# A change to a kernel

A Trainium2 kernel in raw Bass. Each change is traced through the code before it is run; then its result is given, and at the end why.

## The inputs

From the reference program:

~~~python
D_MODEL = 1024
BATCH = 1
SEQ = 256
DEPTH = 2
N_MEM = 256
D_MIX = D_MODEL
NSA_HEADS = 8
NSA_KV_HEADS = 2
NSA_GROUP = NSA_HEADS // NSA_KV_HEADS
HEAD_DIM = 64
D_NSA = NSA_HEADS * HEAD_DIM
D_KV = NSA_KV_HEADS * HEAD_DIM
ROT_DIM = HEAD_DIM // 4
ROPE_THETA = 500000.0
CMP_BLOCK = 32
CMP_STRIDE = 16
CMP_HIDDEN = 256
SEL_BLOCK = 64
SEL_TOPN = 16
WINDOW = 512
Q_BLOCK = 128
D_CONV = D_MIX // 4
CONV_WIDTH = 31
D_POOL = D_MIX // 4
POOL_WINDOWS = (2, 4, 8, 16)
POOL_GROUP = D_POOL // len(POOL_WINDOWS)
IN_SPLITS = (D_NSA,) + (D_KV,) * 6 + (3 * NSA_HEADS, D_CONV, D_CONV, D_POOL)
IN_OFFSETS = tuple(int(v) for v in np.cumsum(IN_SPLITS)[:-1])
D_IN = sum(IN_SPLITS)
XA_HEADS = 4
XA_HEAD_DIM = D_MODEL // XA_HEADS
PEER_HEADS = 8
PEER_KEYS = 128
PEER_EXPERTS = PEER_KEYS ** 2
PEER_QDIM = 256
PEER_HALF = PEER_QDIM // 2
PEER_TOPK = 16
TOKEN_CHUNK = 128
EPS = 1e-6
NEG = -1e30
FORCE = 1e4
kernel_name = 'hymba_style_nsa_conv_pool_peer_block'
~~~

The reference program's inputs, by name, type and shape:

~~~text
x: float32 [1, 256, 1024]
mem: float32 [1, 256, 1024]
positions: int32 [1, 256]
norm_mix_g: float32 [2, 1024]
w_in: float32 [2, 1024, 2072]
cmp_pe: float32 [2, 2, 32, 64]
cmp_w1: float32 [2, 2, 2048, 256]
cmp_w2: float32 [2, 2, 256, 64]
conv_w: float32 [2, 31, 256]
conv_b: float32 [2, 256]
conv_ln_g: float32 [2, 256]
conv_ln_b: float32 [2, 256]
conv_pw_w: float32 [2, 256, 256]
conv_pw_b: float32 [2, 256]
pool_w: float32 [2, 4, 64, 64]
pool_scale: float32 [2, 256]
w_out: float32 [2, 1024, 1024]
norm_xa_g: float32 [2, 1024]
norm_mem_g: float32 [2, 1024]
xa_wq: float32 [2, 1024, 1024]
xa_wkv: float32 [2, 1024, 2048]
xa_wo: float32 [2, 1024, 1024]
norm_ffn_g: float32 [2, 1024]
peer_wq: float32 [2, 1024, 2048]
peer_subkeys: float32 [2, 2, 128, 128]
peer_u: float32 [2, 16384, 1024]
peer_v: float32 [2, 16384, 1024]
final_g: float32 [1024]
~~~

## The kernel

This version passes the check below. Parts that the changes do not touch are left out, as marked.

~~~python
from contextlib import ExitStack
import math
import numpy as np
import concourse.bass as bass
from concourse import mybir
F32 = mybir.dt.float32
I32 = mybir.dt.int32
U32 = mybir.dt.uint32
ALU = mybir.AluOpType
ACT = mybir.ActivationFunctionType
AX = mybir.AxisListType
P = 128
D = 1024
KC = D // P
TILES = 2
S = TILES * P
# ... lines 17 to 29 left out
PAIRS = PH * TOPK
# ... lines 31 to 35 left out
B = 2
NB = PAIRS // B
QUARTER = NB // 4
AHEAD = 5
ROWS = AHEAD * B
# ... lines 41 to 59 left out
BLOCKS = ["ab", "zq", "zk1", "zk2", "ck", "cv", "wo0", "wo1", "xq0", "xq1", "xo0", "xo1", "pq0", "pq1", "pq2", "pq3"]
MEM_BLOCKS = ["mk0", "mk1", "mv0", "mv1"]
WHERE = {n: i for i, n in enumerate(BLOCKS + MEM_BLOCKS)}
STEP_JOBS = {
    "mem_turn": ["MT0", "MT1", "MT2", "MT3"], "mix_norm": ["NT0", "NT1"], "ab": ["AB"], "zq": ["ZQ"], "zk1": ["ZK1"],
    "zk2": ["ZK2"], "branch_gates": ["GT"], "turn_kv": ["KT", "QT", "PM"], "cmp_hidden": ["HID"],
    "cmp_hidden_turn": ["HT"], "cmp_kv": ["KC"],
# ... lines 67 to 71 left out
    "xa_turn": ["XT0", "XT1"], "xa_out": ["XO0", "XO1"], "xo0": ["XW0"], "xo1": ["XW1"],
    "mem_kv0": ["MK0"], "mem_kv1": ["MK1"], "mem_kv2": ["MK2"], "mem_kv3": ["MK3"],
    "mem_kv4": ["MV0"], "mem_kv5": ["MV1"], "mem_kv6": ["MV2"], "mem_kv7": ["MV3"],
    "ffn_norm": ["NF0", "NF1"], "pq0": ["PQ0"], "pq1": ["PQ1"], "pq2": ["PQ2"], "pq3": ["PQ3"],
    "sub_scores0": ["PK0"], "sub_scores1": ["PK1"], "sub_scores2": ["PK2"], "sub_scores3": ["PK3"],
# ... lines 77 to 79 left out
FIRST_JOBS = {"pq0_later": ["PQL"], "sub_scores0_later": ["PKL"]}
JOB_BLOCKS = {"AB": ["ab"], "ZQ": ["zq"], "ZK1": ["zk1"], "ZK2": ["zk2"], "HID": ["ck", "cv"], "WO0": ["wo0"],
              "WO1": ["wo1"], "XQ0": ["xq0"], "XQ1": ["xq1"], "XW0": ["xo0"], "XW1": ["xo1"], "PQ0": ["pq0"],
              "PQ1": ["pq1"], "PQ2": ["pq2"], "PQ3": ["pq3"], "MK0": ["mk0"], "MK2": ["mk1"], "MV0": ["mv0"],
# ... lines 84 to 90 left out
PLAN = ["mix_norm", "zq", "rank1", "rank_more1", "ab", "rank_pairs1", "rank_pairs_more1", "look_up1",
# ... lines 92 to 98 left out
        "xa_scores", "xa_turn", "xa_out", "xo0", "xo1", "ffn_norm", "pq0", "sub_scores0", "rank0", "rank_more0",
        "pq1", "rank_pairs0", "rank_pairs_more0", "sub_scores1", "look_up0", "look_up_more0", "gates0", "pq2",
        "sub_scores2", "pq3", "sub_scores3"]
MEM_PLAN = ["mix_norm", "zq", "rank1", "rank_more1", "ab", "rank_pairs1", "rank_pairs_more1", "look_up1",
            "look_up_more1", "conv_in", "gates1", "zk1", "rank2", "rank_more2", "rank_pairs2", "rank_pairs_more2",
            "look_up2", "look_up_more2", "zk2", "rope", "rank3", "rank_more3", "turn_kv", "rank_pairs3",
            "rank_pairs_more3", "branch_gates", "gates2", "gates3", "look_up3", "look_up_more3", "cmp_in",
            "cmp_hidden", "cmp_hidden_turn", "conv0", "conv1", "cmp_kv", "conv2", "conv3", "cmp_scores",
            "sel_scores", "sel_more", "sel_exps", "cmp_probs", "conv4", "conv5", "cmp_out", "sel_turn", "win_scores",
            "win_more", "win_exps", "conv6", "conv7", "sel_values0", "sel_values1", "sel_out", "conv_norm",
            "win_turn", "conv_act", "win_values0", "win_values1", "win_out", "small_branches", "mix_turn", "wo0",
            "wo1", "xa_norm", "xq0", "xq1", "xa_scores", "xa_turn", "xa_out", "xo0", "xo1", "mem_kv0", "mem_kv1",
            "mem_kv2", "mem_kv3", "mem_kv4", "mem_kv5", "mem_kv6", "mem_kv7", "ffn_norm", "pq0", "sub_scores0",
            "rank0", "rank_more0", "pq1", "rank_pairs0", "rank_pairs_more0", "sub_scores1", "look_up0",
            "look_up_more0", "gates0", "pq2", "sub_scores2", "pq3", "sub_scores3"]
FIRST_PLAN = ["mix_norm", "rope_tables", "zq", "mem_norm", "rope_sin", "ab", "conv_in", "zk1", "conv0", "conv1",
              "mem_turn", "zk2", "conv2", "conv3", "mem_gain", "mem_kv0", "rope", "turn_kv", "cmp_in",
              "branch_gates", "mem_kv1", "conv4", "conv5", "cmp_hidden", "sel_scores", "sel_more", "cmp_hidden_turn",
              "sel_exps", "mem_kv2", "conv6", "conv7", "cmp_kv", "sel_turn", "conv_norm", "cmp_scores", "win_scores",
# ... lines 118 to 128 stand in the diff
             "first_out"]
LENGTH = {"mix_norm": 4, "ab": 4, "zq": 4, "zk1": 4, "zk2": 4, "conv_in": 0, "conv": 2, "rope": 3, "branch_gates": 0,
          "sel_exps": 0, "win_exps": 0, "sel_values": 4, "win_values": 4, "turn_kv": 5, "rank": 3, "rank_more": 2, "rank_pairs": 3, "rank_pairs_more": 3, "look_up": 3, "look_up_more": 3,
          "gates": 2, "first_out": 2, "cmp_in": 6, "cmp_hidden": 6,
          "cmp_hidden_turn": 2, "cmp_kv": 2, "cmp_scores": 4, "sel_scores": 4, "sel_more": 3, "cmp_probs": 3, "cmp_out": 3,
          "sel_turn": 4, "win_scores": 4, "win_more": 3, "sel_out": 2, "conv_norm": 4, "win_turn": 4, "conv_act": 3,
          "win_out": 2, "small_branches": 3, "mix_turn": 2, "wo": 9, "xa_norm": 7, "xq": 8, "xa_scores": 6,
# ... lines 136 to 141 stand in the diff
    for name, length in zip(plan, lengths):
        passed += length
        due = within * passed // sum(lengths)
        vector[name] = due - done
        tensor[name] = max(due - LAG, 0) - max(done - LAG, 0)
        done = due
    scalar = {**vector, "start": 0, plan[0]: vector[plan[0]] + AT_START}
# ... lines 149 to 155 stand in the diff
    TURN_PARTS.append(round((2 * math.pi - sum(TURN_PARTS)) * 2 ** _bits) / 2 ** _bits)
TURN_PARTS.append(2 * math.pi - sum(TURN_PARTS))
ROUNDER = 1.5 * 2 ** 23
SIGNALS = [
    "tile_consts_loaded", "smalls_loaded", "fixed_loaded", "ident_loaded", "mem_loaded", "final_gain_loaded",
    "x_loaded", "x_later_loaded", "out_stored", "mix_gain_loaded", "zq_half_loaded",
    "vector_step", "kv_rope_done", "cmp_in_built", "h_scaled", "cmp_max_taken", "cmp_probs_ready",
    "sel_scored", "win_scored", "o_mixed", "conv_out", "conv_var", "conv_affine", "conv_silu",
    "x_mixed", "x_attended", "norm_var", "norm_rstd", "xs_max", "xs_probs", "experts_ranked", "mem_gained",
    "rope_reduced", "zeroed", "routed",
    "scalar_step", "norm_squares", "norm_std", "x_normed", "z_copied", "gate_exp", "b_exp", "q_turned",
    "k_turned", "v_kept", "pool_kept", "cmp_hidden", "cmp_exp", "cmp_turned", "sel_exp", "sel_turned", "win_exp",
    "win_turned", "pool_mean", "conv_std", "conv_exp", "cat_ready", "xq_ready", "xs_exp", "xs_turned", "xo_ready",
    "pq_ready", "pk_ready", "gate_exps", "mem_turned", "mem_k_ready", "mem_v_ready", "rope_sin",
    "first_routed", "gates_ready", "gates_spread", "h_taken", "dots_done", "slots_free", "mem_g_kept",
    "gelu_done", "diag_done", "mem_g_loaded", "experts_added", "out_ready",
    "final_var", "final_std",
]
def build_program(nc, a):
    with ExitStack() as ctx:
# ... lines 176 to 179 left out
        uv_rows = sb("uv_rows", [P, ROWS, 2, D])
        w_ring = sb("w_ring", [P, RING, KC * BLK])
        zq_kept = sb("zq_kept", [P, KC * BLK // 2])
        mem_k = sb("mem_k", [P, KC, N_MEM])
        mem_v = sb("mem_v", [P, 2, D])
        xs = sb("xs", [P, TILES * D])
        h_t = sb("h_t", [P, KC, P])
# ... lines 187 to 197 left out
        h_scale = sb("h_scale", [P, 1])
# ... lines 199 to 202 left out
        diag = sb("diag", [P, ROWS, HT])
        ident_st = sb("ident_st", [P, HT])
        ident = sb("ident", [P, P])
# ... lines 206 to 208 left out
        fixed = sb("fixed", [P, HEADS + TOPK + HALF + 2 * KC])
# ... lines 210 to 215 left out
        st = sb("st", [P, 96])
# ... lines 217 to 219 left out
        act_b = sb("act_b", [P, AHEAD, B])
        gelu_b = sb("gelu_b", [P, AHEAD, B])
# ... lines 222 to 225 left out
        h_ps = psum("h_ps", [P, D])
# ... lines 227 to 238 left out
        xq_t = area3[:, 0:D].rearrange("p (c t) -> p c t", c=KC)
# ... lines 240 to 246 left out
        cat_t = h_t
        rope_tmp = [area2[:, 1024 + 160 * i:1184 + 160 * i].rearrange("p (h d) -> p h d", h=20) for i in range(4)]
        xo_t = cat_t
        landed = [ctx.enter_context(nc.semaphore(f"rows_landed{j}")) for j in range(ROWS)]
        sems = {n: ctx.enter_context(nc.semaphore(n)) for n in SIGNALS}
# ... lines 252 to 256 left out
        def small(name, lo=0, n=None):
            at, w = SMALL[name]
            return smalls[:, at + lo:at + (w if n is None else lo + n)]
        def tile_const(name, lo=0, n=None):
            at, w = TC[name]
            return tcon[:, at + lo:at + (w if n is None else lo + n)]
        def stage(dense, experts, mem_layer=None, first=False, last=False):
            plan = LAST_PLAN if last else FIRST_PLAN if first else PLAN if mem_layer is None else MEM_PLAN
            turns = {} if first else LAST_TURNS if last else TURNS if mem_layer is None else MEM_TURNS
            if dense is not None:
                layer, tile = dense // TILES, dense % TILES
            own_half = dense is not None and tile == 0
            step_jobs = {**STEP_JOBS, **(TILE0_JOBS if own_half else {}), **(FIRST_JOBS if first else {})}
            jobs = [job for name in plan for job in step_jobs.get(name, ())]
            blocks = [b for job in jobs for b in JOB_BLOCKS.get(job, ())]
            at = {n: i for i, n in enumerate(jobs)}
            places = FIRST_PLACES if first else [i % RING for i in range(len(blocks))]
            place = dict(zip(blocks, places))
            use = {b: places[:i + 1].count(places[i]) for i, b in enumerate(blocks)}
            def held_earlier(name):
                return next((b for b in blocks if place[b] == place[name] and use[b] == use[name] - 1), None)
            last_use = {b: LAST_USE[b] for b in blocks}
            if first:
                last_use["pq0"] = "PQL"
            score_jobs, score_heads, keys, key_chunks = (2, 4, P, 1) if own_half else (4, 2, S, 2)
            loads_smalls = own_half
            etile = experts % TILES if experts is not None else None
            mem_raw, mem_t, mem_g, mem_g_later = (
                uv_rows[:, i, :, :] if i == 0 else uv_rows[:, i, :, :].rearrange("p a (c m) -> p (a c) m", m=N_MEM)
                for i in range(4))
            if not first:
# ... lines 288 to 293 stand in the diff
                return (earlier + k) % ROWS
            def landed_by(k):
                return (served + k) // ROWS * 16 + 16
            def bank_of(job):
                return bank[at[job] % BANKS]
            def wait_filled(eng, job):
                eng.wait_ge(filled[at[job] % BANKS], at[job] // BANKS + 1)
            def wait_drained(eng, job):
                eng.wait_ge(drained[at[job] % BANKS], at[job] // BANKS + 1)
            def drain(ins, job):
                ins.then_inc(drained[at[job] % BANKS], 1)
            def place_rows(name):
                if place[name] < RING:
                    return w_ring[:, place[name], :]
                at_slot = SPARE_SLOT + 2 * (place[name] - RING)
                return uv_rows[:, at_slot:at_slot + 2, :, :].rearrange("p s a n -> p (s a n)")
            def weights(name):
                return place_rows(name).rearrange("p (c n) -> p c n", c=KC)
# ... lines 312 to 328 left out
            def run(eng, name, steps, batch_run):
                b = 0
                for step_name in ["start"] + plan:
                    if step_name in steps:
                        steps[step_name]()
                    n = turns.get(name, {}).get(step_name, 0)
                    if n:
                        batch_run(b, b + n)
                        b += n
                if experts is not None:
                    batch_run(b, NB)
            with nc.Block(no_gpsimd_drain=not last) as block:
                @block.sync
                def _(sp):
# ... lines 343 to 345 left out
                    def block_of(name, lo=0, n=KC * BLK):
                        src_layer = mem_layer if name in MEM_BLOCKS else layer
# ... lines 348 to 360 left out
                    if first:
                        sp.dma_start(xs[:, 0:D], a["x"][:, 0, :]).then_inc(sems["x_loaded"], 16)
                        sp.dma_start(ident[:, :], a["ident"]).then_inc(sems["ident_loaded"], 16)
# ... lines 364 to 374 left out
                    elif loads_smalls:
                        load_kept()
                        load_smalls(0, N_SMALL).then_inc(sems["smalls_loaded"], 16)
                    if dense is not None and not first:
                        load_tile_consts()
                    for i, name in enumerate(blocks):
                        if first and i < 3:
                            continue
                        if mem_layer == 1 and name == "mk0":
# ... lines 384 to 402 left out
                def _(pool):
                    def spread_gate(k, earlier=served):
                        nc.gpsimd.tensor_tensor(diag[:, slot_of(k, earlier), :], ident_st[:, :],
                                                gate[:, k:k + 1].to_broadcast([P, HT]), ALU.mult).then_inc(
                                                    sems["gates_spread"], 1)
# ... lines 408 to 412 left out
                    if first:
                        pool.wait_ge(sems["first_routed"], 1)
                        pool.wait_ge(sems["mem_g_kept"], 16)
                        for k in range(ROWS):
                            if k == 8:
                                pool.wait_ge(sems["first_routed"], 2)
                            for name, job in (("pq1", "PQ1"), ("pq2", "PQ2")):
# ... lines 420 to 423 left out
                        for k in range(ROWS):
                            spread_gate(k)
                        pool.wait_ge(sems["gates_spread"], ROWS)
                    else:
                        for k in range(ROWS, PAIRS):
                            if k % (PAIRS // 4) == 0:
                                pool.wait_ge(sems["gates_ready"], k // (PAIRS // 4))
                            pool.wait_ge(sems["slots_free"], k - ROWS + 1)
                            gather(k)
                            spread_gate(k)
                    if not first and not last:
                        pool.wait_ge(sems["gates_ready"], 4)
                        for k in range(ROWS):
                            pool.wait_ge(sems["slots_free"], PAIRS + k - ROWS + 1)
                            gather(k, served_next)
                            spread_gate(k, served_next)
                        pool.wait_ge(sems["gates_spread"], PAIRS)
                @block.vector
                def _(dve):
# ... lines 443 to 449 stand in the diff
                                                   act_b[:, k // B % AHEAD, k % B:k % B + 1]).then_inc(
# ... lines 451 to 457 stand in the diff
                            for r in range(2):
                                part = xs[r * HT:(r + 1) * HT, etile * D + c * BLK:etile * D + (c + 1) * BLK]
                                v.tensor_tensor(part, part, acc_pe[c * HT:(c + 1) * HT, r * BLK:(r + 1) * BLK],
                                                ALU.add).then_inc(sems["experts_added"], 1)
                        dve.wait_ge(sems["experts_added"], 4)
                    norms = [0]
                    def norm_tail():
                        norms[0] += 1
                        dve.wait_ge(sems["norm_squares"], norms[0])
                        v.tensor_scalar(st[:, 1:2], st[:, 0:1], 1.0 / D, EPS, ALU.mult, ALU.add).then_inc(
                            sems["norm_var"], 1)
                        dve.wait_ge(sems["norm_std"], norms[0])
                        v.reciprocal(st[:, 3:4], st[:, 2:3]).then_inc(sems["norm_rstd"], 1)
                    def gain_rows(jobs2, gain):
                        for i, job in enumerate(jobs2):
                            wait_filled(dve, job)
                            ins = v.tensor_tensor(
                                h_t[:, 4 * i:4 * i + 4, :], bank_of(job)[:, :].rearrange("p (c t) -> p c t", c=4),
# ... lines 476 to 509 left out
                    def start():
                        if experts is not None:
                            experts_start()
                        if first:
# ... lines 514 to 517 left out
                            step.mark(v.tensor_tensor(ident_st[:, :], ident[:, 0:HT], ident[:, HT:P], ALU.add))
                            halves = ident[:, :].rearrange("p (k r i) -> p k r i", k=2, r=2)
# ... lines 520 to 525 left out
                    def mem_gain():
                        dve.wait_ge(sems["mem_turned"], 4)
                        for gained, of in ((mem_g, 0), (mem_g_later, 1)):
                            v.tensor_tensor(gained, mem_t, gain_mem[:, of * KC:(of + 1) * KC].unsqueeze(2).to_broadcast(
                                [P, KC, N_MEM]), ALU.mult).then_inc(sems["mem_gained"], 1)
                    def mix_norm():
# ... lines 532 to 594 left out
                    def cmp_kv():
                        wait_filled(dve, "KC")
                        step.mark(v.tensor_copy(cmp_kt[:, :], bank_of("KC")[:, 0:NC]))
                        ins = v.tensor_tensor(
                            cmp_vb[:, :, :].rearrange("p (k g) d -> p k g d", k=KV_HEADS),
                            bank_of("KC")[:, NC:NC + P].rearrange("p (k d) -> p k d", k=KV_HEADS).unsqueeze(2)
# ... lines 601 to 603 left out
                        drain(ins, "KC")
# ... lines 605 to 702 left out
                    def ffn_norm():
# ... lines 704 to 730 left out
                    def rank_half(groups, part):
                        if part == 1:
                            pass
                        elif groups[0] == 0:
                            dve.wait_ge(sems["pk_ready"], 1)
                        elif first:
# ... lines 737 to 775 left out
                            step(v.tensor_copy(expert_base[:, :], small("first")))
# ... lines 777 to 781 left out
                    def early_pairs():
# ... lines 783 to 792 left out
                        step(v.tensor_copy(expert_base[:, :], small("first")))
# ... lines 794 to 820 left out
                        dve.wait_ge(sems["final_std"], 1)
                        step(v.reciprocal(st[:, 3:4], st[:, 2:3]))
                        v.scalar_tensor_tensor(out=rows, in0=rows, scalar=st[:, 3:4], in1=final_gain,
                                               op0=ALU.mult, op1=ALU.mult).then_inc(sems["out_ready"], 1)
                    taps = [CONV_W * i // 8 for i in range(9)]
                    steps = {
                        "start": start, "rope_tables": rope_tables, "rope_sin": rope_sin, "mem_norm": mem_norm,
                        "mem_gain": mem_gain, "mix_norm": mix_norm, "conv_in": conv_in, "rope": rope, "branch_gates": branch_gates,
                        "cmp_in": cmp_inputs, "cmp_kv": cmp_kv,
                        "sel_scores": lambda: score_pairs("SS", "sel_scored", 0),
                        "sel_more": lambda: score_pairs("SS", "sel_scored", 1),
                        "win_more": lambda: score_pairs("SW", "win_scored", 1), "cmp_scores": cmp_scores,
                        "cmp_probs": cmp_probs, "cmp_out": lambda: branch_out("OC", 0, st[:, 24:32], o_sum),
                        "sel_out": sel_out, "win_scores": win_scores, "win_out": win_out,
                        "conv_norm": conv_norm,
                        "wo0": lambda: add_to_x("WO0", 0, "x_mixed"), "wo1": lambda: add_to_x("WO1", 1, "x_mixed"),
                        "xa_norm": xa_norm, "xa_scores": xa_scores, "xa_turn": xa_probs,
                        "xo0": lambda: add_to_x("XW0", 0, "x_attended"),
# ... lines 839 to 844 stand in the diff
                        steps[f"gates{i}"] = lambda i=i: expert_gates(i)
                        signal = "routed" if i else "first_routed"
                        for part, more in enumerate(("", "_more")):
                            groups, heads = range(4 * i, 4 * i + 4), range(2 * i, 2 * i + 2)
                            if first and i == 0:
                                groups, heads = range(0, 2), range(0, 1)
                            steps[f"rank{more}{i}"] = lambda g=groups, p=part: rank_half(g, p)
                            steps[f"rank_pairs{more}{i}"] = lambda h=heads, p=part: rank_pairs(h, p)
                            steps[f"look_up{more}{i}"] = lambda h=heads, s=signal, p=part: look_up(h, s, p)
                            if first and i == 0:
                                steps[f"rank{more}0_later"] = lambda p=part: rank_half(range(2, 4), p)
                                steps[f"rank_pairs{more}0_later"] = lambda p=part: rank_pairs(range(1, 2), p)
                                steps[f"look_up{more}0_later"] = lambda p=part: look_up(range(1, 2), "first_routed", p)
                    run(dve, "vector", steps, batch_run)
                    if experts is not None:
                        experts_end()
                    if last:
                        dve.wait_ge(sems["norm_squares"], 3)
                        v.scalar_tensor_tensor(out=st[:, 1:2], in0=st[:, 4:5], scalar=D * EPS, in1=st[:, 5:6],
                                               op0=ALU.add, op1=ALU.add).then_inc(sems["final_var"], 1)
                        dve.wait_ge(sems["final_std"], 2)
                        step(v.reciprocal(st[:, 3:4], st[:, 2:3]))
                        for c in range(2):
                            cols = slice(c * BLK, (c + 1) * BLK)
                            rows = xs[:, D + c * BLK:D + (c + 1) * BLK]
                            v.scalar_tensor_tensor(out=rows, in0=rows, scalar=st[:, 3:4], in1=final_gain[:, cols],
                                                   op0=ALU.mult, op1=ALU.mult).then_inc(sems["out_ready"], 1)
                        dve.wait_ge(sems["out_ready"], 3)
                @block.scalar
                def _(act):
                    s = nc.scalar
                    step = Steps(act, sems["scalar_step"])
                    def batch_run(b0, b1):
                        for b in range(b0, b1):
                            if last and b == NB - 1:
                                for k in range(b * B, b * B + B):
                                    at_b = slice(k % B, k % B + 1)
                                    act.wait_ge(sems["dots_done"], k + 1)
                                    s.activation(gelu_b[:, b % AHEAD, at_b], act_b[:, b % AHEAD, at_b],
                                                 ACT.Gelu_apprx_tanh, scale=h_scale[:, 0:1]).then_inc(
                                                     sems["gelu_done"], 1)
                                    act.wait_ge(sems["gelu_done"], b + k % B + 1)
                                    act.wait_ge(sems["gates_spread"], k - ROWS + 1)
# ... lines 888 to 894 stand in the diff
                            act.wait_ge(sems["gelu_done"], b + 1)
                            for k in range(b * B, b * B + B):
                                if k >= ROWS:
                                    act.wait_ge(sems["gates_spread"], k - ROWS + 1)
                                s.activation(diag[:, slot_of(k), :], diag[:, slot_of(k), :], ACT.Copy,
                                             scale=gelu_b[:, b % AHEAD, k % B:k % B + 1]).then_inc(
                                                 sems["diag_done"], 1)
                    norms = [0]
                    def norm(src, out, squares):
                        norms[0] += 1
                        s.activation(squares, src, ACT.Square, accum_out=st[:, 0:1]).then_inc(sems["norm_squares"], 1)
                        act.wait_ge(sems["norm_var"], norms[0])
                        s.activation(st[:, 2:3], st[:, 1:2], ACT.Sqrt).then_inc(sems["norm_std"], 1)
                        act.wait_ge(sems["norm_rstd"], norms[0])
                        s.activation(out, src, ACT.Copy, scale=st[:, 3:4]).then_inc(sems["x_normed"], 1)
                    def sqrt_table():
                        if first:
                            act.wait_ge(sems["zeroed"], 1)
                            s.activation(roots[:, 0:1], zero[:, 0:1], ACT.Sqrt)
                    def tile_norm():
                        norm(xs[:, tile * D:(tile + 1) * D], x_n, x_n)
                    def tile_rstd():
                        norms[0] += 1
# ... lines 918 to 946 left out
                    def mem_turn():
# ... lines 948 to 950 left out
                    def mix_norm():
# ... lines 952 to 959 left out
                    def copy_z(i):
                        if i and experts is not None:
# ... lines 962 to 1050 left out
                    def xa_out():
# ... lines 1052 to 1056 left out
                    def ffn_norm():
# ... lines 1058 to 1077 left out
                    steps = {
                        "first_out": first_out,
                        "start": start, "rope_sin": rope_sin, "mem_norm": mem_norm, "mem_turn": mem_turn,
                        "mix_norm": mix_norm, "conv_in": conv_in, "zq": lambda: copy_z(0),
# ... lines 1082 to 1089 left out
                        "win_exps": lambda: exp_heads("win_scored", "win_exp", 48), "win_turn": win_turn,
                        "conv_norm": conv_norm, "conv_act": conv_act, "small_branches": small_branches,
                        "mix_turn": lambda: copy_bank(cat_t[:, 0:4, :], "OT", "cat_ready", view=c_t(4)),
                        "xa_norm": xa_norm, "xa_scores": xa_scores, "xa_turn": xa_turn, "xa_out": xa_out,
                        "ffn_norm": ffn_norm,
                    }
                    for i in range(2):
                        steps[f"xq{i}"] = lambda i=i: copy_bank(xq_t[:, 4 * i:4 * i + 4, :], f"XQ{i}", "xq_ready",
                                                                view=c_t(4))
                    for i in range(8):
                        steps[f"mem_kv{i}"] = lambda i=i: mem_kv(i)
                    for i in range(4):
                        steps[f"pq{i}"] = lambda i=i: queries(f"PQ{i}", 4 * i, 4)
                        steps[f"gates{i}"] = lambda i=i: gate_exps(i)
                        steps[f"sub_scores{i}"] = lambda i=i: sub_scores(f"PK{i}", 4 * i, 4)
                    if first:
                        steps["pq0"] = lambda: queries("PQ0", 0, 2)
                        steps["pq0_later"] = lambda: queries("PQL", 2, 2)
                        steps["sub_scores0"] = lambda: sub_scores("PK0", 0, 2)
                        steps["sub_scores0_later"] = lambda: sub_scores("PKL", 2, 2)
                    run(act, "scalar", steps, batch_run)
                    if last:
                        for c in range(2):
                            act.wait_ge(sems["experts_added"], 2 * c + 2)
                            s.activation(junk[:, c * BLK:(c + 1) * BLK], xs[:, D + c * BLK:D + (c + 1) * BLK],
                                         ACT.Square, accum_out=st[:, 4 + c:5 + c]).then_inc(sems["norm_squares"], 1)
                        act.wait_ge(sems["final_var"], 2)
                        s.activation(st[:, 2:3], st[:, 1:2], ACT.Sqrt, scale=1.0 / D).then_inc(sems["final_std"], 1)
                @block.tensor
                def _(pe):
                    def batch_run(b0, b1):
                        for k in range(b0 * B, b1 * B):
                            if last and k >= PAIRS - 3 * B and k % B == 0:
                                for _ in range(3):
                                    pe.matmul(bank[0][:, :], ident[:, :], mem_v[:, 0, 0:BLK], start=True, stop=True)
                            pe.wait_ge(sems["diag_done"], k + 1)
                            for c in range(2):
                                for r in range(2):
                                    tok = slice(r * HT, (r + 1) * HT)
                                    mm = pe.matmul(acc_pe[c * HT:(c + 1) * HT, r * BLK:(r + 1) * BLK],
                                                   diag[tok, slot_of(k), :],
                                                   uv_rows[tok, slot_of(k), 1, c * BLK:(c + 1) * BLK], start=(k == 0),
                                                   stop=False, skip_group_check=True)
                            mm.then_inc(sems["slots_free"], 1)
                    def open_job(job):
                        if at[job] >= BANKS:
                            pe.wait_ge(drained[at[job] % BANKS], at[job] // BANKS)
                        return bank_of(job)
                    def close_job(mm, job):
                        mm.then_inc(filled[at[job] % BANKS], 1)
                    def need_weights(name):
                        pe.wait_ge(w_landed[place[name]], 16 * use[name])
                        return weights(name)
                    def turn(job, sources):
                        out = open_job(job)
                        for i, src in enumerate(sources):
                            mm = pe.transpose(out[:, i * P:(i + 1) * P], src, ident[:, :])
# ... lines 1147 to 1157 left out
                    def query_rows():
                        out, later = open_job("ZQ"), weights("zq")
                        kept = zq_kept[:, :].rearrange("p (c n) -> p c n", c=KC // 2)
                        for c in range(KC):
                            if c % 4 == 0:
                                if c:
                                    need_weights("zq")
                                elif own_half:
# ... lines 1166 to 1168 left out
                            w = kept[:, c, :] if c < KC // 2 else later[:, c, :]
                            mm = pe.matmul(out[:, :], h_t[:, c, :], w, start=(c == 0), stop=(c == KC - 1))
                        close_job(mm, "ZQ")
                    def rows_product(job, w, lhs):
                        close_job(product(open_job(job)[:, :], [(lhs[:, c, :], w[:, c, :]) for c in range(KC)]), job)
                    def cols_product(job, w, of=range(4)):
                        out = open_job(job)
                        for o in of:
                            mm = product(out[:, (o - of[0]) * P:(o - of[0] + 1) * P],
                                         [(w[:, c, o * P:(o + 1) * P], h_t[:, c, :]) for c in range(KC)])
                        close_job(mm, job)
                    def mem_turn():
                        for m in range(2):
                            turn_normed([f"MT{2 * m}", f"MT{2 * m + 1}"], mem_raw[:, m, :])
                    def mem_kv(i):
# ... lines 1184 to 1189 left out
                        if i < 4:
                            job = f"MK{i}"
                            out = open_job(job)
                            for n in range(2):
                                o = 2 * k + n
                                mm = product(out[:, n * N_MEM:(n + 1) * N_MEM],
                                             [(w[:, c, o * P:(o + 1) * P], mem_g[:, c, :]) for c in range(KC)])
                        else:
                            job = f"MV{i - 4}"
                            mm = product(open_job(job)[:, :],
                                         [(mem_g[:, c, k * P:(k + 1) * P], w[:, c, :]) for c in range(KC)])
# ... lines 1201 to 1208 left out
                    def keep_warm():
                        pe.wait_ge(sems["ident_loaded"], 16)
                        for _ in range(4):
                            pe.matmul(h_ps[:, 0:P], ident[:, :], ident[:, :], start=True, stop=True)
                    def mix_norm():
# ... lines 1214 to 1219 left out
                    def gate_products():
                        wg = small("wg").rearrange("p (c n) -> p c n", c=KC)
                        if loads_smalls:
                            pe.wait_ge(sems["smalls_loaded"], 16)
                        close_job(product(open_job("GT")[:, 0:24], [(h_t[:, c, :], wg[:, c, :]) for c in range(KC)]),
# ... lines 1225 to 1257 left out
                    def cmp_kv():
                        pe.wait_ge(sems["cmp_hidden"], 1)
                        wait_drained(pe, "HT")
                        out = open_job("KC")
# ... lines 1262 to 1269 left out
                        close_job(mm, "KC")
# ... lines 1271 to 1291 left out
                    def cmp_scores():
                        wait_drained(pe, "KC")
# ... lines 1294 to 1369 left out
                    def xa_out():
# ... lines 1371 to 1373 left out
                        for i in range(2):
                            out = open_job(f"XO{i}")
                            for k in range(4):
                                o = 4 * i + k
                                mm = product(out[:, k * P:(k + 1) * P],
                                             [(mem_v[:, m, o * P:(o + 1) * P], xprobs_t[:, o // 2, m, :])
                                              for m in range(2)])
                            close_job(mm, f"XO{i}")
                    def xo(i):
                        pe.wait_ge(sems["xo_ready"], 2)
                        rows_product(f"XW{i}", need_weights(f"xo{i}"), xo_t)
                    def sub_scores(job, lo, n, copies):
                        subk = small("subk").rearrange("p (e n) -> p e n", e=2)
                        pe.wait_ge(sems["pq_ready"], copies)
                        out = open_job(job)
                        for k in range(n):
                            j = lo + k
# ... lines 1391 to 1402 stand in the diff
                        "zk2": lambda: rows_product("ZK2", need_weights("zk2"), h_t),
                        "branch_gates": gate_products, "turn_kv": turn_kv, "cmp_hidden": cmp_hidden,
                        "cmp_hidden_turn": cmp_hidden_turn,
                        "sel_scores": lambda: scores("SS", 2), "cmp_kv": cmp_kv, "cmp_scores": cmp_scores,
                        "cmp_probs": cmp_probs, "sel_turn": lambda: turn_probs("TS", "sel_exp"), "cmp_out": cmp_out,
                        "win_scores": lambda: scores("SW", 3),
                        "win_turn": lambda: turn_probs("TW", "win_exp"),
                        "conv_norm": conv_norm,
                        "conv_act": conv_act, "small_branches": small_branches, "mix_turn": mix_turn,
                        "xa_norm": lambda: x_turned(["NX0", "NX1"], "x_mixed"), "xa_scores": xa_scores, "xa_turn": xa_turn,
                        "xa_out": xa_out, "ffn_norm": lambda: x_turned(["NF0", "NF1"], "x_attended"),
                    }
                    for i in range(2):
                        steps[f"sel_values{i}"] = lambda i=i: weighted("OS", 0, "sel_turned", i)
                        steps[f"win_values{i}"] = lambda i=i: weighted("OW", 1, "win_turned", i)
                        steps[f"wo{i}"] = lambda i=i: wo(i)
                        steps[f"xq{i}"] = lambda i=i: cols_product(f"XQ{i}", need_weights(f"xq{i}"))
                        steps[f"xo{i}"] = lambda i=i: xo(i)
                    for i in range(8):
                        steps[f"mem_kv{i}"] = lambda i=i: mem_kv(i)
                    for i in range(4):
                        steps[f"pq{i}"] = lambda i=i: cols_product(f"PQ{i}", need_weights(f"pq{i}"))
                        steps[f"sub_scores{i}"] = lambda i=i: sub_scores(f"PK{i}", 4 * i, 4, i + (2 if first else 1))
                    if first:
                        steps["pq0"] = lambda: cols_product("PQ0", need_weights("pq0"), range(0, 2))
                        steps["pq0_later"] = lambda: cols_product("PQL", need_weights("pq0"), range(2, 4))
                        steps["sub_scores0"] = lambda: sub_scores("PK0", 0, 2, 1)
                        steps["sub_scores0_later"] = lambda: sub_scores("PKL", 2, 2, 2)
                    run(pe, "tensor", steps, batch_run)
            nc.gpsimd.sem_clear(range(stage_sems[0], stage_sems[-1] + 1))
            nc.all_engine_barrier(sem_only=True)
        stage(0, None, mem_layer=0, first=True)
        stage(1, 0, mem_layer=1)
# ... lines 1436 to 1466 left out
def kernel(**inputs):
# ... lines 1468 to 1471 left out
    blocks = np.zeros((DEPTH * len(WHERE), P, KC * BLK), np.float32)
# ... lines 1473 to 1506 left out
    fixed = np.concatenate([
        head_mask, np.tile(np.arange(TOPK, dtype=np.float32), (P, 1)), np.tile(freqs, (P, 1)),
        given["norm_mem_g"].reshape(DEPTH, KC, P).transpose(2, 0, 1).reshape(P, DEPTH * KC)], 1)
    arrays = {
# ... lines 1511 to 1514 left out
        "ident": np.eye(P, dtype=np.float32), "fixed": fixed,
# ... lines 1516 to 1525 left out
    args["mem_gained"] = nc.dram_tensor("mem_gained", (P, KC * N_MEM), F32, kind="Internal").ap()
# ... lines 1527 to 1530 left out
~~~

## The check

Each version is built for the chip and then run in the instruction-level simulator with its race detector on. The run must end, and the outputs must be finite and agree with the reference within bounds. A version can fail by a data race, a semaphore race, a deadlock, NaN or inf, wrong values, a read of memory that it has not written, or a refusal by the build. The simulator fills memory that was never written with NaN and refuses most reads of bytes that still belong to an earlier tile.

## Change 1, to the kernel above

~~~diff
--- before.py
+++ after.py
@@ -118,11 +118,11 @@
               "win_more", "win_exps", "mem_kv3", "cmp_probs", "conv_act", "sel_values0", "sel_values1", "cmp_out",
               "win_turn", "sel_out", "win_values0", "win_values1", "win_out", "small_branches", "mix_turn", "wo0",
               "wo1", "mem_kv4", "xa_norm", "mem_kv5", "xq0", "xq1", "xa_scores", "mem_kv6", "xa_turn", "mem_kv7",
-              "xa_out", "xo0", "xo1", "keep_warm", "ffn_norm", "pq0", "sub_scores0", "rank0", "early_pairs",
-              "rank_more0", "rank_pairs0", "rank_pairs_more0", "look_up0", "look_up_more0", "pq0_later", "pq1",
-              "sub_scores0_later", "rank0_later", "rank_more0_later", "rank_pairs0_later", "rank_pairs_more0_later",
-              "look_up0_later", "look_up_more0_later", "pq2", "gates0", "sub_scores1", "pq3", "sub_scores2",
-              "sub_scores3"]
+              "xa_out", "xo0", "xo1", "keep_warm", "ffn_norm", "pq0", "sub_scores0", "h_turn", "rank0",
+              "early_pairs", "rank_more0", "rank_pairs0", "rank_pairs_more0", "look_up0", "look_up_more0",
+              "pq0_later", "pq1", "sub_scores0_later", "rank0_later", "rank_more0_later", "rank_pairs0_later",
+              "rank_pairs_more0_later", "look_up0_later", "look_up_more0_later", "early_dots0", "pq2", "gates0",
+              "early_dots1", "early_dots2", "sub_scores1", "pq3", "sub_scores2", "sub_scores3"]
 LAST_PLAN = ["rank1", "rank_more1", "rank_pairs1", "rank_pairs_more1", "gates1", "look_up1", "look_up_more1",
              "rank2", "rank_more2", "rank_pairs2", "rank_pairs_more2", "gates2", "look_up2", "look_up_more2",
              "rank3", "rank_more3", "rank_pairs3", "rank_pairs_more3", "gates3", "look_up3", "look_up_more3",
@@ -136,6 +136,7 @@
           "xa_turn": 4, "xa_out": 4, "xo": 9, "ffn_norm": 8, "pq": 8, "sub_scores": 2, "mem_kv": 8}
 LAG = 1
 AT_START = 1
+EARLY = 3
 def spread(plan, within):
     lengths = [LENGTH[name if name in LENGTH else name.rstrip("0123456789")] for name in plan]
     vector, tensor, done, passed = {"start": AT_START}, {}, 0, 0
@@ -149,7 +150,10 @@
     tensor[plan[0]] += AT_START
     return {"vector": vector, "scalar": scalar, "tensor": tensor}
 TURNS = spread(PLAN, NB - 2)
-MEM_TURNS = spread(MEM_PLAN, NB - 2)
+MEM_TURNS = spread(MEM_PLAN, NB - 2 - EARLY + AT_START)
+MEM_TURNS["vector"]["start"] = EARLY
+for _engine in ("scalar", "tensor"):
+    MEM_TURNS[_engine]["start"] = EARLY - AT_START
 LAST_TURNS = spread(LAST_PLAN, 21)
 TURN_PARTS = [6.25]
 for _bits in (10, 20):
@@ -288,6 +292,7 @@
                 mem_g = area2[:, :].rearrange("p (c m) -> p c m", c=KC)
             def ranked(q):
                 return q if q else 2 if first else 4
+            dotted = EARLY if mem_layer == 1 else 0
             served = experts * PAIRS if experts is not None else 0
             served_next = served + PAIRS if experts is not None else 0
             def slot_of(k, earlier=served):
@@ -443,7 +448,7 @@
                     v = nc.vector
                     step = Steps(dve, sems["vector_step"])
                     def batch_run(b0, b1):
-                        for k in range(b0 * B, b1 * B):
+                        for k in range(max(b0, dotted) * B, b1 * B):
                             dve.wait_ge(landed[slot_of(k)], landed_by(k))
                             u_row = uv_rows[:, slot_of(k), 0, :]
                             v.tensor_tensor_reduce(u_row, u_row, h_ps[:, :], 1.0, 0.0, ALU.mult, ALU.add,
@@ -451,7 +456,11 @@
                                                        sems["dots_done"], 1)
                     def experts_start():
                         step(v.tensor_copy(h_scale[:, :], st[:, 3:4]))
+                        if not dotted:
+                            dve.wait_ge(sems["h_taken"], 1)
+                    def early_dots(b):
                         dve.wait_ge(sems["h_taken"], 1)
+                        batch_run(b, b + 1)
                     def experts_end():
                         dve.wait_ge(sems["slots_free"], PAIRS)
                         for c in range(2):
@@ -839,6 +848,8 @@
                         "xo1": lambda: add_to_x("XW1", 1, "x_attended"),
                         "ffn_norm": ffn_norm, "first_out": first_out, "early_pairs": early_pairs,
                     }
+                    for i in range(EARLY):
+                        steps[f"early_dots{i}"] = lambda i=i: early_dots(i)
                     for i in range(8):
                         steps[f"conv{i}"] = lambda i=i: conv_taps(taps[i], taps[i + 1])
                     for i in range(4):
@@ -888,7 +899,8 @@
                                     s.activation(diag[:, slot_of(k), :], diag[:, slot_of(k), :], ACT.Copy,
                                                  scale=gelu_b[:, b % AHEAD, at_b]).then_inc(sems["diag_done"], 1)
                                 return
-                            act.wait_ge(sems["dots_done"], b * B + B)
+                            if b >= dotted:
+                                act.wait_ge(sems["dots_done"], (b - dotted) * B + B)
                             s.activation(gelu_b[:, b % AHEAD, :], act_b[:, b % AHEAD, :],
                                          ACT.Gelu_apprx_tanh, scale=h_scale[:, 0:1]).then_inc(
                                              sems["gelu_done"], 1)
@@ -1391,12 +1403,14 @@
                             mm = product(out[:, k * P:(k + 1) * P], [(pq_t[:, j, :], subk[:, j % 2, :])])
                         close_job(mm, job)
                     def start():
-                        if experts is not None:
-                            for c in range(KC):
-                                mm = pe.transpose(h_ps[:, c * P:(c + 1) * P], h_t[:, c, :], ident[:, :])
-                            mm.then_inc(sems["h_taken"], 1)
+                        if experts is not None and not dotted:
+                            h_turn()
+                    def h_turn():
+                        for c in range(KC):
+                            mm = pe.transpose(h_ps[:, c * P:(c + 1) * P], h_t[:, c, :], ident[:, :])
+                        mm.then_inc(sems["h_taken"], 1)
                     steps = {
-                        "start": start, "mem_turn": mem_turn, "mix_norm": mix_norm, "keep_warm": keep_warm,
+                        "start": start, "mem_turn": mem_turn, "mix_norm": mix_norm, "keep_warm": keep_warm, "h_turn": h_turn,
                         "ab": lambda: cols_product("AB", need_weights("ab")),
                         "zq": query_rows,
                         "zk1": lambda: rows_product("ZK1", need_weights("zk1"), h_t),
~~~

### Trace

1. Hunks in order.
 - FIRST_PLAN gains `h_turn` after `sub_scores0`, `early_dots0` before `pq2`, and `early_dots1`, `early_dots2` after `gates0`.
 - `EARLY = 3` is new.
 - MEM_TURNS is spread over NB - 4, with `start` set to 3 (vector) and 2 (scalar, tensor).
 - `dotted` is 3 in the stage with `mem_layer == 1`, else 0.
 - The vector `batch_run` starts at `max(b0, dotted) * B` (act_b, uv_rows, h_ps, dots_done).
 - `experts_start` waits on h_taken only when not dotted; `early_dots(b)` waits on it and runs one batch.
 - The vector steps table gains three entries.
 - The scalar `batch_run` waits on dots_done only for `b >= dotted`, with the count lowered by dotted.
 - The tensor `start` skips the transposes when dotted; `h_turn` holds them.

2. New plan names. `run` executes a step only when the engine's dictionary has it, so `h_turn` runs on the tensor queue alone and `early_dots0..2` on vector alone. None of them adds a job to STEP_JOBS in the printed lines, so the bank rotation is unaltered.

3. `h_turn` in stage 0. It transposes eight 128-column chunks of h_t into h_ps, 1024 fp32 columns, each chunk inside one bank. Is h_t complete by then? `pq0` precedes it on the same queue and already reads h_t through `cols_product`, so whatever orders pq0 after the gain rows orders the transposes too. The other printed writer of h_ps is `keep_warm`, earlier on the tensor queue, where matmuls complete in program order. The operands (SBUF in, PSUM out, identity) are those of the old `start`.

4. Early dots in stage 0. There `dotted` is 0 and `served` is 0, so `early_dots0` handles k = 0, 1, `early_dots1` k = 2, 3, and `early_dots2` k = 4, 5. Slots are 0 to 5 and `landed_by` gives 16 each. The pool loop `for k in range(ROWS)` gathers k = 0..9 in that stage. Can the wait on landed be circular? Gathers wait on first_routed (vector, from look-ups earlier in the plan), mem_g_kept and, in lines left out, something about PQ1 and PQ2. Those jobs are filled by the tensor queue; their printed drainage is the scalar `queries`. Nothing printed after early_dots on vector is needed by them, so no cycle appears.

5. `wait_ge(sems["h_taken"], 1)`: the sole increment in stage 0 is the last transpose. All three early batches see 1. The tensor_tensor_reduce has one PSUM tensor input (h_ps) and one SBUF input, which is legal and identical to the former form.

6. Stage end. The increments of dots_done to 6 have no waiter in stage 0. Could the `sem_clear` meet them? The block is `nc.Block(no_gpsimd_drain=not last)`, whose flag exempts gpsimd only, so the vector queue is drained at the block's end. The existing pk_ready increments for PK1 to PK3 rest on the same end of block: `rank1`, `rank2` and `rank3` read their results in the following stage. The act_b columns for batches 0 to 2 are thus ordered before the next stage, as is h_ps.

7. Stage 1 vector counts. `start` asks for `batch_run(0, 3)`: range(6, 6) is empty. Batch 3 covers k = 6, 7 and brings dots_done to 2; scalar at b = 3 waits for (3-3)*2+2 = 2. At a middle trip b = 10 scalar waits for 16, reached after k = 21. At b = NB-1 it waits for PAIRS - 6, the total posted. The counts agree.

8. Ring reuse. Batch 5 rewrites act_b slot 0 at k = 10, after landed for that gather, which waits for slots_free 1, after diag_done 1, after gelu of batch 0. That chain still holds without the removed wait. u_row of slot 0 was written before the stage boundary, so its regather is ordered as well.

9. The wait removed on scalar for b = 0, 1, 2. What did `act.wait_ge(sems["dots_done"], b * B + B)` order? It ordered act_b, closed in step 6. The same instruction also reads `scale=h_scale[:, 0:1]`. Who writes h_scale? `experts_start` does: `step(v.tensor_copy(h_scale[:, :], st[:, 3:4]))`, called from vector `start` only when `experts is not None`. Stage 0 has experts None, so the first write is in stage 1, in the same block as the gelu, not before the barrier.

10. Does another line order them? Formerly vector copied h_scale, waited through `step`, then ran dots and raised dots_done, which scalar awaited. Now `step` raises vector_step, and the printed scalar code waits on no such count before the gelu. MEM_TURNS["scalar"]["start"] is 2, so scalar runs its `start` and then `batch_run(0, 2)`; for b = 0 the first instruction is the gelu with no semaphore wait. h_scaled is listed among SIGNALS, but the printed copy does not increment it. The scalar `start` body is left out; no printed line supplies the order. The Trainium skill's overview states that engines run in parallel and synchronize only through semaphores, so this is an unordered write by vector and read by scalar of the 4 bytes per partition of h_scale.

11. What would the read return? If scalar came first, h_scale would hold unwritten NaN, since no earlier printed stage wrote it. The vector copy is a one-column instruction at the head of its stage, so the value may well be right by timing; the pair remains unordered on any schedule.

12. Remaining places. With the tensor `start` empty in stage 1, h_ps from stage 0 stays intact: MEM_PLAN has neither keep_warm nor h_turn. Tensor and scalar turns both open with two batches, and tensor's wait on diag_done. The diag slots for k below 10 were spread in stage 0 and closed by `pool.wait_ge(sems["gates_spread"], ROWS)`.

13. Weighing: counts, slots and PSUM use hold up. The single fault is h_scale, written by vector and read by scalar in stage 1 with the ordering wait gone for batches 0 to 2. A race detector should report it at the first gelu; the uninitialised read depends on timing and ranks below. A data race is forecast, with the unseen scalar `start` as the remaining doubt.

Verdict before the run: it fails with a data race (chance of passing: 10 in 100).

### Result

The version failed with a data race.

~~~text
RaceCondition: Single-core race (core 0)
READ(h_scale) without proper synchronization with prior op WRITE(h_scale) which is DVE instruction #278, but this READ is only synchronized with DVE instructions through #277.
Prior Instruction I-2424 : DVE TensorCopy out=[dt.float32@h_scale_set:[[1, 128], [1, 1]]] in=[dt.float32@st_set+3:[[96, 128], [1, 1]]]  update:S[vector_step]++1
Current Instruction I-3283 : ACT Activation out=[dt.float32@gelu_b_set:[[10, 128], [1, 2]]] in=[dt.float32@act_b_set:[[10, 128], [1, 2]], 0, dt.float32@h_scale_set:[[1, 128], [1, 1]], 0] func=ActivationFunctionType.Gelu_apprx_tanh  update:S[gelu_done]++1
~~~

## Trying a fix

Steps 9 and 10 found it: DVE #278, I-2424, is the h_scale copy in stage 1's `experts_start`; I-3283 is the scalar gelu, ordered only through #277. A repair must order them; copying in stage 0's last early batch, after `gates0`, uses the block end.

~~~diff
--- before.py
+++ after.py
@@ -456,8 +456,10 @@
                                                        sems["dots_done"], 1)
                     def experts_start():
-                        step(v.tensor_copy(h_scale[:, :], st[:, 3:4]))
                         if not dotted:
+                            step(v.tensor_copy(h_scale[:, :], st[:, 3:4]))
                             dve.wait_ge(sems["h_taken"], 1)
                     def early_dots(b):
+                        if b == EARLY - 1:
+                            step(v.tensor_copy(h_scale[:, :], st[:, 3:4]))
                         dve.wait_ge(sems["h_taken"], 1)
                         batch_run(b, b + 1)
~~~

Stage 1 then only reads h_scale, written before the stage boundary that already orders act_b. No vector step printed after `early_dots2` in FIRST_PLAN changes st column 3, so the copied value should equal the old one. The remaining risks are the left-out ordering of the st write within stage 0, the internals of Steps, and a second fault behind the first report, such as ring reuse. Those are modest beside the direct closure. Chance of passing: 84 in 100.

The patched version passed the check.

The pass confirms that a copy made in `early_dots2` orders the write before the gelu and keeps the values within bounds in the simulator; neither version was run on a chip. The patch cures the fault and keeps all six early dots. It gives up only the copy's place at the head of stage 1, and adds one step wait in stage 0's last early batch. The forecast left the ordering of the st write in left-out lines open; the detector found no race there.

## Why change 1 failed

The deciding rule is on a skill page: the Trainium skill's overview says engines run in parallel and synchronize only through semaphores. Before the change, scalar's dots_done wait came after both the copy and the dots, so one wait covered h_scale as well as act_b. A chip could therefore read h_scale before the copy lands; how often is not run.

The trace in hindsight. Steps 9 and 10 decided it: they asked what else the removed dots_done wait ordered, and found h_scale. The counts of step 7 hold: batch 3 raises dots_done to 2, k = 6 to 21 give 16, and the last wait is PAIRS - 6.

Step 10 rested on scalar's left-out `start`, and the message settles that doubt: nothing there orders the pair. Step 4 rested partly on left-out gather lines; the patched version ran to its end, so no deadlock lies there. Step 11's early read of unwritten memory was not seen: the message names the copy as the prior operation, so in that run the copy came first, by timing alone.

To carry over. When work moves to an earlier stage and its wait is dropped in the later one, list every operand of the instruction after that wait, per-partition scales included, and check that each one's write moved too or is still ordered before the read in some other way, such as another wait or a barrier.
